# A change to a kernel

A Trainium2 kernel in raw Bass. Each change is traced through the code before it is run; then its result is given, and at the end why.

## The inputs

From the reference program:

~~~python
D_MODEL = 1024
BATCH = 1
SEQ = 512
DEPTH = 2
GRID_W = 64
CTX_LEN = 256
BRANCH_W = D_MODEL // 2
N_BRANCH = 3
M_HEADS = 4
M_DV = BRANCH_W // M_HEADS
M_DQK = M_DV // 2
M_CHUNK = 128
M_INIT = -1e30
POOL_GROUPS = 4
POOL_GC = BRANCH_W // POOL_GROUPS
POOL_WINDOWS = (2, 4, 8, 16)
NA_HEADS = 8
NA_DH = BRANCH_W // NA_HEADS
NA_KH = 8
NA_KW = 16
N_EXPERTS = 16
EXPERT_FF = D_MODEL
EC_FACTOR = 2
ROPE_BASE = 10000.0
RMS_EPS = 1e-6
N_MOD = 6
SPLIT_SIZES = (M_HEADS * M_DQK, M_HEADS * M_DQK, M_HEADS * M_DV, M_HEADS * M_DV, 4 * M_HEADS,
               POOL_GROUPS * POOL_GC, NA_HEADS * NA_DH, NA_HEADS * NA_DH, NA_HEADS * NA_DH,
               N_BRANCH * D_MODEL)
PROJ_W = sum(SPLIT_SIZES)
kernel_name = 'hybrid_mlstm_pool_natten_ecmoe_dit'
_drawn_inputs = setup_inputs
def setup_inputs(seed: int = 0) -> dict:
    key = jax.random.key(seed)
    ks = jax.random.split(key, 20)
    f32 = jnp.float32
    def nrm(k, shape, scale):
        return jax.random.normal(k, shape, f32) * scale
    D = D_MODEL
    lin = jnp.linspace(3.0, 6.0, M_HEADS, dtype=f32)
    gb_base = jnp.zeros((4, M_HEADS), f32).at[1].set(lin).at[3].set(lin)
    return {
        'x': nrm(ks[0], (BATCH, SEQ, D), 1.0),
        'c': nrm(ks[1], (BATCH, D), 1.0),
        'ctx': nrm(ks[2], (BATCH, CTX_LEN, D), 1.0),
        'c_ctx': nrm(ks[3], (D,), 1.0),
        'norm_gain': 1.0 + nrm(ks[4], (DEPTH, 4, D), 0.05),
        'ada_w': nrm(ks[5], (DEPTH, D, N_MOD * D), 0.5 * D ** -0.5),
        'ada_b': nrm(ks[6], (DEPTH, N_MOD * D), 0.02),
        'w_in': nrm(ks[7], (DEPTH, D, PROJ_W), D ** -0.5),
        'mlstm_gate_bias': gb_base[None] + nrm(ks[8], (DEPTH, 4, M_HEADS), 0.1),
        'pool_w': nrm(ks[9], (DEPTH, POOL_GROUPS, POOL_GC, POOL_GC), POOL_GC ** -0.5),
        'pool_scale': 1.0 + nrm(ks[10], (DEPTH, BRANCH_W), 0.1),
        'na_rpb': nrm(ks[11], (DEPTH, NA_HEADS, 2 * NA_KH - 1, 2 * NA_KW - 1), 0.1),
        'w_branch': nrm(ks[12], (DEPTH, N_BRANCH, BRANCH_W, D), BRANCH_W ** -0.5),
        'w_out': nrm(ks[13], (DEPTH, D, D), D ** -0.5),
        'router_w': nrm(ks[14], (DEPTH, D, N_EXPERTS), D ** -0.5),
        'w_gate': nrm(ks[15], (DEPTH, N_EXPERTS, D, EXPERT_FF), D ** -0.5),
        'w_up': nrm(ks[16], (DEPTH, N_EXPERTS, D, EXPERT_FF), D ** -0.5),
        'w_down': nrm(ks[17], (DEPTH, N_EXPERTS, EXPERT_FF, D), EXPERT_FF ** -0.5),
    }
def setup_inputs(seed=0):
    import zlib
    import numpy as np
    out = dict(_drawn_inputs(seed))
    spreads = {}
    factors = {'na_rpb': 3.789}
    for name, (base, spread) in spreads.items():
        noise = np.random.default_rng([zlib.crc32(name.encode()), seed]).standard_normal(out[name].shape)
        drawn = base * np.exp(spread * noise) if base else spread * noise
        out[name] = __import__('jax').numpy.asarray(drawn.astype(out[name].dtype))
    for name, factor in factors.items():
        out[name] = (out[name] * factor).astype(out[name].dtype)
    return out
~~~

## The kernel

This version passes the check below. Parts that the changes do not touch are left out, as marked.

~~~python
import concourse.bass as bass
from concourse import mybir
from contextlib import ExitStack
F32 = mybir.dt.float32
F32R = mybir.dt.float32r
U32 = mybir.dt.uint32
ALU = mybir.AluOpType
ACT = mybir.ActivationFunctionType
AX = mybir.AxisListType
D, S, CTX, DEPTH = 1024, 512, 256, 2
TOK = S + CTX
P = 128
KD = D // P
LT, CT = S // P, CTX // P
NT = LT + CT
# ... lines 16 to 19 left out
GW, ROWS = 64, 8
NB, QC, KC = 4, 16, 32
KSTART = [0, 8, 24, 32]
WINDOWS = (2, 4, 8, 16)
NE, FF = 16, 1024
# ... lines 25 to 28 left out
RPW = 64
LCOL, CCOL = 8, 8 + S + 8
CI, CU, CL, CMF, CMB, CNM, CED, CCOS, CSIN, CSEL = 0, 128, 256, 384, 512, 640, 768, 832, 1088, 1344
CW = 1360
# ... lines 33 to 57 left out
        for part, pos in enumerate((tk // GW, tk % GW)):
# ... lines 59 to 64 left out
def build(nc, A, out):
    ctx = ExitStack()
    with ctx:
# ... lines 68 to 70 left out
        def sem(name):
            if name not in made:
                made[name] = ctx.enter_context(nc.semaphore(name))
            return made[name]
# ... lines 75 to 84 left out
        zone = sb("zone", ZW)
# ... lines 86 to 95 left out
        cst = sb("cst", CW)
        ones = sb("ones", P)
# ... lines 98 to 100 left out
        def cut(area, off, pattern=None, width=None, parts=P, **k):
            ap = area[0:parts, off:off + width]
            return ap.rearrange(pattern, **k) if pattern else ap
# ... lines 104 to 119 left out
        ident = cst[:, CI:CI + P]
# ... lines 121 to 123 left out
        def sm(width, pattern=None, **k):
            o = at[0]
            at[0] += width
            assert at[0] <= 3440
            return cut(small, o, pattern, width, **k)
# ... lines 129 to 135 left out
        def cS(l, i):
            return modc[l][:, 24 * i:24 * i + 8, :]
        ss, ssx, rstd = sm(NT), sm(NT), sm(NT)
        rw = sm(KD * NE, "p (k n) -> p k n", k=KD)
        held = [x_raw[:, 4096:5120], x_raw[:, 5120:6144], cst[:, 128:1152], small[:, at[0]:at[0] + 1024]]
        gw = sm(KD * 32, "p (k n) -> p k n", k=KD)
        gbias = sm(16)
        gates = sm(NT * 16)
        def g64(n):
            return [sm(64, "p (r c) -> p r c", r=2) for _ in range(n)]
        lf, ga, gt1, mprev, mlast, amax, ucol, xp2 = g64(8)
        xpa = sm(192, "p (x r c) -> p x r c", x=3, r=2)
        xp0, xp1, xp3 = xpa[:, 0], xpa[:, 1], xpa[:, 2]
        dec2 = sm(24, "p (r c g) -> p r c g", r=2, c=NT)
        amx = sm(1)
        rden, dn = sm(4), sm(4)
        mx8 = sm(8)
# ... lines 153 to 158 stand in the diff
        rwA = [sm(KD * 32, "p (k n) -> p k n", k=KD) for _ in range(2)]
# ... lines 160 to 165 stand in the diff
        qk_tm = cut(zone, 9216, "p (c n) -> p c n", 3072, c=NT)
        hsum = cut(zone, 12288, "p (c n) -> p c n", 3072, c=NT)
        o = Z0
        v_ext = cut(zone, o, "p (c h n) -> p c h n", 3096, c=NT, h=MH); o += 3096
# ... lines 170 to 174 left out
        gTs, cm, uS = [cut(zone, o + P * i, None, P, parts=64) for i in range(3)]; o += 1024
# ... lines 176 to 209 left out
        ytmp = cut(zone, 6144, None, 1024)
        yjunk = cut(zone, 8192, None, 1024)
        xst = [cut(zone, at_, None, 1024) for at_ in (11264, 14336)]
        xT = [cut(zone, at_, "p (k t) -> p k t", 1024, k=KD) for at_ in (7168, 21504)]
# ... lines 214 to 222 stand in the diff
        gidx = cut(zone, 26700, None, NE + 2).bitcast(U32)
        icur = cut(zone, 26720, None, 1).bitcast(U32)
        twide = cut(zone, 26100, "p (x g n) -> p x g n", 512, parts=2 * NE, x=2, g=2)
        gval = cut(zone, 26722, "p (g e) -> p g e", 2 * NE, g=2)
        sidx = cut(zone, 26754, "p (g e) -> p g e", 2 * NE, g=2).bitcast(U32)
        gcur = cut(zone, 26786, None, 2)
        iprev = cut(zone, 26788, None, 2).bitcast(U32)
# ... lines 230 to 233 left out
        lrow = cut(zone, 26710, None, 1).bitcast(U32)
# ... lines 235 to 248 left out
        idxf, idx1 = cut(zone, 26620, None, NE), cut(zone, 26640, None, 1)
# ... lines 250 to 254 left out
        pidx = cut(zone, 26700, None, 8).bitcast(U32)
# ... lines 256 to 261 left out
        def bank(j):
            return PS[j // 2][:, (j % 2) * 512:(j % 2) * 512 + 512]
# ... lines 264 to 271 left out
        def add(key, src, slot, pat, **k):
# ... lines 273 to 307 left out
        SPLITS = [(name, half) for name in ("qk", "v", "o", "kn", "qn", "vn", "pu") for half in HALVES.get(name, (0, 1))] \
# ... lines 309 to 329 left out
        def streams(l):
            return [(0, 0, S)] + ([(1, S, CTX)] if l == 0 else [])
        def br_hi(b):
            return br_up[:, b] if b < 2 else br_lo[:, 0]
        def both():
            return [(0, 0, S), (1, S, CTX)]
        def near_rows(l):
            return l > 0
        SETS = [[(0, 0, 64, 2, 0), (1, 64, 32, 4, 512)], [(0, 0, 64, 2, 0)]]
        nslot = [96, 64]
# ... lines 340 to 347 stand in the diff
        def end_dve(l, name):
            return len(END_DVE) * l + END_DVE.index(name) + 1
        def end_act(l, name):
            return len(END_ACT) * l + END_ACT.index(name) + 1
        def gate_pe(l, name):
            return len(GATE_PE) * l + GATE_PE.index(name) + 1
        def gate_dve(l, name):
            return len(GATE_DVE) * l + GATE_DVE.index(name) + 1
        N1_PS = ((0, 1, 2, 3, 0, 1, 2, 3), (0, 1, 2, 3, 1, 2, 3, 2))
        QK_BANKS, V_BANKS = (0, 1, 2, 3, 4, 5), (6, 0, 1, 2, 3, 4)
        def first_visit(r, c):
            return (FW.index(c) < BWD.index(c)) == (r == 0)
        def scan_outputs(l):
            return [(r, (FW, BWD)[r][st]) for st in range(6) for r in range(2) if (FW, BWD)[r][st] < nt(l)]
        def att_steps(l):
            st = [("L", hg, b, 2 * hg + i) for hg in range(2) for b in range(NB) for i in range(2)]
# ... lines 364 to 370 left out
        def _(pe):
            mm, tr = nc.tensor.matmul, nc.tensor.transpose
            def unit(key):
                src, slot, count, _, _ = units[key]
# ... lines 375 to 378 left out
            def split_unit(l, *key):
                pe.wait_ge(sem("w_lo"), l * NSP + SPLITS.index(key) + 1)
# ... lines 381 to 411 left out
            for l in range(DEPTH):
# ... lines 413 to 460 left out
                def gate_weights():
                    pe.wait_ge(sem("gw_in"), 48 * (l + 1))
                    for n, (src, k) in enumerate([(src, k) for src in (hi_r, lo_r) for k in range(KD)]):
                        q = k % 4
                        for _, t0, tw in both():
                            i = mm(PS[3][32 * q:32 * q + 32, t0:t0 + tw], gw[:, k, :], src[:, k, t0:t0 + tw].bitcast(F32),
                                   start=(n < 4), stop=(n >= 12), skip_group_check=True)
                    i.then_inc(sem("narrow"), 1)
# ... lines 469 to 479 stand in the diff
                    mm(b7[:, 96:120], tri_f, lf[:, 0, 0:24], start=True, stop=True)
                    mm(b7[:, 120:144], tri_b, lf[:, 1, 0:24], start=True, stop=True)
                    mm(b7[:, 144:192], ones[:, :], lf[:, :, 0:24], start=True, stop=True).then_inc(sem("gate_pe"), 1)
                def gate_rows():
                    pe.wait_ge(sem("gate_dve"), gate_dve(l, "ga"))
                    tr(b7[0:64, 192:320], ga.rearrange("p r c -> p (r c)"), ident).then_inc(sem("gate_pe"), 1)
                def maxima_back():
                    pe.wait_ge(sem("gate_dve"), gate_dve(l, "cm"))
                    mm(b7[:, 320:384], amx[0:64, 0:1].to_broadcast([64, P]), ident[0:64, 0:64], start=True, stop=True)
                    tr(b7[:, 384:448], cm, ident[0:64, 0:64]).then_inc(sem("gate_pe"), 1)
                def u_rows():
                    pe.wait_ge(sem("gate_dve"), gate_dve(l, "gexp"))
                    tr(b7[0:64, 192:320], ucol.rearrange("p r c -> p (r c)"), ident).then_inc(sem("gate_pe"), 1)
# ... lines 493 to 554 left out
                def state_terms(n):
                    st, r = n // 2, n % 2
# ... lines 557 to 572 left out
                for n in range(12):
                    st, r = n // 2, n % 2
# ... lines 575 to 686 left out
                def values(n):
# ... lines 688 to 695 left out
                    b7 = bank(6 + grp % 2)
# ... lines 697 to 746 left out
                def gate_products(n):
                    q = n // 2
                    w = [x(1 + q % 2, ring_r).rearrange("p (k n) -> p k n", k=KD) for x in (unit_hi, unit_lo)]
                    pe.wait_ge(sem("w_lo"), l * NSP + SPLITS.index(("bg", q)) + 1)
# ... lines 751 to 755 left out
                    if n == 3 * KD - 1:
                        i.then_inc(sem("end_pe"), 1)
# ... lines 758 to 771 left out
                for n in range(3 * KD):
# ... lines 773 to 780 left out
                    if f % 2 == 0:
                        pe.wait_ge(sem("w_lo"), l * NSP + SPLITS.index(("wb", q)) + 1)
# ... lines 783 to 795 left out
                def x_cols(t):
# ... lines 797 to 800 left out
                    for k in range(KD):
                        i = tr(PS[2][:, k * P:(k + 1) * P], x_sb[:, t, k * P:(k + 1) * P], ident)
                    i.then_inc(sem("x_T"), 1)
                def route(t):
# ... lines 805 to 808 left out
                    for k in range(KD):
                        q = k % 4
                        i = mm(bank(6)[32 * q:32 * q + 32, 0:P], rwA[t // LT][:, k, :], xT[t % 2][:, k, :],
                               start=(k < 4), stop=(k >= 4), skip_group_check=True)
                    i.then_inc(sem("route"), 1)
# ... lines 814 to 826 stand in the diff
                    pe.wait_ge(sem(("mg_free", "mg_sg")[t]), l * PER["mg_free"] + 23)
                    out_part(t, 0, range(KD - 1))
                pe.wait_ge(sem("wa_lo"), wa(l, None))
                for t in range(2):
# ... lines 831 to 834 left out
                n_t = nt(l)
                for t in range(2, n_t):
# ... lines 837 to 843 left out
                        x_cols(1)
                        out_part(t, 1, range(4))
                        route(0)
                        out_part(t, 1, range(4, KD)).then_inc(sem("y"), 1)
# ... lines 848 to 853 stand in the diff
                        out_part(t, 1, range(KD)).then_inc(sem("y"), 1)
# ... lines 855 to 869 stand in the diff
                    for k in range(KD):
                        i = mm(PS[2 + s][:, k * P:(k + 1) * P], cG[1][:, k, s:s + 1].to_broadcast([P, P]), ident,
                               start=True, stop=True)
                    i.then_inc(sem("end_pe"), 1)
                ns = nslot[l]
                if not first:
                    pe.wait_ge(sem("early_in"), 32 * (l + 1) + 48)
# ... lines 877 to 887 stand in the diff
                        return xe[0:ns, 512 * (k // 4) + k % 4:512 * (k // 4) + 512:4]
                    return xe[0:ns, k * P:(k + 1) * P]
                def gather_T(e, add_):
                    pe.wait_ge(sem("xe_in"), l * PER["xe_in"] + 16 * e + 16 * (1 + add_))
                    pe.sem_inc(sem("turn"), 1)
                    for k in range(KD):
                        i = tr(PS[0][:, k * 128:k * 128 + ns], rows_of(k), ident[0:ns, 0:ns])
                    i.then_inc(sem("xe_T"), 1)
                if not first:
                    pe.wait_ge(sem("icur"), PER["icur"] + 2)
# ... lines 898 to 903 left out
                def in_half(s, gi, rows=None):
                    w = rows or [slot_ap(s)[:, k * D:(k + 1) * D] for k in range(4)]
                    _, c0, M, G, _ = SETS[l][gi]
# ... lines 907 to 915 left out
                def out_half(s, gi, at_=None):
                    w = (slot_ap(s) if at_ is None else at_).rearrange("p (k n) -> p k n", k=4)
                    _, _, M, G, _ = SETS[l][gi]
# ... lines 919 to 925 left out
                def place(e, t):
                    pe.wait_ge(sem("oh_add"), 4 * e + (t + 1))
                    pe.sem_inc(sem("turn"), 1)
# ... lines 929 to 940 left out
                def expert(e, hot, turns=(None, None)):
                    pe.wait_ge(sem("xeT"), l * PER["xeT"] + e + 1)
                    for s in (0, 2):
                        if s == 2 and hot and turns[0]:
                            pair_T(turns[0])
                        if s == 2:
                            pe.wait_ge(sem("ytm"), l * PER["ytm"] + e + 1)
                            pe.sem_inc(sem("turn"), 1)
                            if hot:
                                pe.wait_ge(sem("oh"), e + 1)
                                pe.sem_inc(sem("turn"), 1)
                        for half in range(2):
# ... lines 953 to 955 left out
                            if not use_held:
                                unit_in(e, s + half)
                                pe.sem_inc(sem("turn"), 1)
# ... lines 959 to 978 left out
                    if first:
                        gather_T(e, 1)
                        pe.wait_ge(sem("hid_c"), e + 2)
                        pe.sem_inc(sem("turn"), 1)
# ... lines 983 to 986 left out
                    pe.sem_inc(sem("turn"), 1)
                    for s in (4, 5):
                        pe.wait_ge(w_ready(s), e * 16 + 16 * (moe_base[l][s] + 1))
                        pe.sem_inc(sem("turn"), 1)
# ... lines 991 to 993 left out
                    if first:
                        pe.wait_ge(sem("hidC"), e + 1)
                        pe.sem_inc(sem("turn"), 1)
                        for s in (4, 5):
                            out_half(s, 1).then_inc(sem("unit_done"), 1)
                def last_expert(e):
# ... lines 1000 to 1032 left out
                    mm(bank(6)[:, 0:1], both_halves, ssx[:, 0:1], start=True, stop=True).then_inc(sem("fix_pe"), 1)
# ... lines 1034 to 1043 left out
        def _(act):
            A_ = nc.scalar.activation
            n_link = [0]
            def link(ins):
                n_link[0] += 1
                ins.then_inc(sem("act_link"), 1)
                act.wait_ge(sem("act_link"), n_link[0])
            def split(l, h):
                _, slot, count, _, _ = units[(l,) + SPLITS[h]]
# ... lines 1053 to 1057 left out
            act.dma_start(cst[:, :], A["tables"]).then_inc(sem("const_in"), 16)
            for l in range(DEPTH):
# ... lines 1060 to 1064 left out
                for r0, r1, src in rows:
                    act.dma_start(stage[l][r0:r1, :], src).then_inc(sem("stage_in"), 16)
            for l in range(DEPTH):
# ... lines 1068 to 1111 left out
                A_(part, PS[3][:, 0:TOK], ACT.Copy).then_inc(sem("part"), 1)
                def u_load(u):
                    r, c = outs[u]
                    st = (FW, BWD)[r].index(c)
                    src = u_dram[l][32 * r + 4 * st:32 * r + 4 * st + 4, :].rearrange("(o h) t -> o (h t)", o=1)
                    act.dma_start(U[u % 3], src.to_broadcast([P, 512])).then_inc(sem(f"U_in{u % 3}"), 16)
# ... lines 1118 to 1144 left out
                def decays(u):
                    r, c = outs[u]
                    st = (FW, BWD)[r].index(c)
# ... lines 1148 to 1167 left out
                def squares(c):
                    act.wait_ge(sem("m_hs"), l * PER["m_hs"] + summed.index(c) + 1)
# ... lines 1170 to 1296 left out
                for n in range(3 * KD):
# ... lines 1298 to 1301 left out
                    if n == 3 * KD - 1:
                        act.wait_ge(sem("end_pe"), end_pe(l, "h_used"))
# ... lines 1304 to 1319 left out
                for t in WA_ORDER[:1 + nt(l)]:
                    if t is None:
                        act.wait_ge(sem("end_dve"), end_dve(l, "acc7"))
# ... lines 1323 to 1334 left out
                def x_scaled(t):
                    act.wait_ge(sem("rstx"), l * PER["rstx"] + t + 1)
                    if t >= 2:
                        act.wait_ge(sem(f"xn_out{t % 2}"), l * PER["xn_out"] + 16 * (t // 2))
                    A_(xst[t % 2], x_sb[:, t, :], ACT.Copy, scale=rstx[:, t:t + 1]).then_inc(sem("xst"), 1)
# ... lines 1340 to 1353 left out
                n_t = nt(l)
                for t in range(n_t):
# ... lines 1356 to 1364 left out
                    if t < n_t - 1:
                        x_square(t)
                    if t:
                        x_scaled(t - 1)
                x_half(n_t - 1)
# ... lines 1370 to 1378 stand in the diff
                i.then_inc(sem("end_act"), 1)
                ns = nslot[l]
                act.drain().then_inc(sem("ytm"), 1)
                def act_expert(e, turn=None):
# ... lines 1383 to 1438 left out
        def _(dve):
            V = nc.vector
            n_link = [0]
            def link(ins):
                n_link[0] += 1
                ins.then_inc(sem("dve_link"), 1)
                dve.wait_ge(sem("dve_link"), n_link[0])
            def ada_cols(l, g, b):
                dve.wait_ge(sem("ada_T"), 3 * l + g + 1)
                src = bank(b).rearrange("p (u q m) -> p u q m", u=4, q=4)[:, :, :, 0:2]
                V.tensor_tensor(modc[l][:, 16 * g:16 * g + 16, :].rearrange("p (q u) s -> p u q s", u=4), src,
                                pcol[l][:, 48 + 16 * g:64 + 16 * g].rearrange("p (q u) -> p u q", u=4)
                                .unsqueeze(3).to_broadcast([P, 4, 4, 2]), ALU.add).then_inc(sem("ada_read"), 1)
# ... lines 1452 to 1483 left out
            V.memset(rw, 0.0).then_inc(sem("set_up"), 1)
# ... lines 1485 to 1487 left out
            V.memset(ones[:, :], 1.0).then_inc(sem("set_up"), 1)
            dve.wait_ge(sem("const_in"), 16)
            for l in range(DEPTH):
                first = l == 0
                if first:
# ... lines 1493 to 1498 left out
                    dve.sem_inc(sem("set_up"), 1)
                def row_scaled(t):
# ... lines 1501 to 1503 left out
                    if t % 2:
                        V.tensor_scalar(xn[:, t, :], x_sb[:, t, :], rstd[:, t:t + 1], None, ALU.mult).then_inc(sem("n1_dve"), 1)
# ... lines 1506 to 1517 left out
                dve.sem_inc(sem("n1_dve"), 1)
# ... lines 1519 to 1524 left out
                for k in range(KD):
                    dve.wait_ge(sem("n1_T"), l * KD + k + 1)
                    V.tensor_scalar(PS[N1_PS[l][k]][:, S:TOK], PS[N1_PS[l][k]][:, S:TOK], cA[0][:, k, 1:2], cS(l, 0)[:, k, 1:2],
                                    ALU.mult, ALU.add).then_inc(sem("n1_colC"), 1)
# ... lines 1529 to 1536 left out
                b7 = bank(7)
# ... lines 1538 to 1549 left out
                V.tensor_tensor(lf[:, :, 0:24], lf[:, :, 0:24], gt1[:, :, 0:24], ALU.subtract).then_inc(sem("gate_dve"), 1)
# ... lines 1551 to 1578 left out
                V.tensor_copy(uS, b7[0:64, 192:320]).then_inc(sem("gate_dve"), 1)
                for t in range(LT):
# ... lines 1581 to 1593 left out
                    V.tensor_tensor(qk_tm[:, t, :], t_rope[0], t_rope[1], ALU.add).then_inc(sem("rope"), 1)
# ... lines 1595 to 1608 left out
                for n in range(12):
                    st, r = n // 2, n % 2
# ... lines 1611 to 1659 left out
                def fin(grp):
                    kind, hg, b, _ = steps[grp * 2]
                    dve.wait_ge(sem("a_B"), l * PER["a_B"] + grp + 1)
                    src, mul = bank(6 + grp % 2)[:, 0:256], rowB[grp % 2]
                    if kind == "L":
                        dst = brT[:, 2, 2 * hg:2 * hg + 2, 0:S].rearrange("p f (r b q) -> p f r b q", r=ROWS, b=NB)[:, :, :, b, ::-1]
                        src, mul = [x.rearrange("p (f r q) -> p f r q", f=2, r=ROWS) for x in (src, mul)]
                    else:
                        dst = brT[:, 2, 2 * hg:2 * hg + 2, S + b * P:S + (b + 1) * P]
                        src, mul = [x.rearrange("p (f q) -> p f q", f=2) for x in (src, mul)]
                    V.tensor_tensor(dst, src, mul, ALU.mult).then_inc(sem("a_fin"), 1)
                def maxima(n):
                    for q in range(2):
# ... lines 1673 to 1675 left out
                        if steps[n][0] == "L":
# ... lines 1677 to 1680 left out
                            V.tensor_reduce(nmx[:, x:x + 1], sp_, AX.X, ALU.max, negate=True).then_inc(sem("a_max"), 1)
# ... lines 1682 to 1690 left out
                maxima(0)
                maxima(1)
                out_gain(l, 0)
                in_scale(l, 1)
                out_gain(l, 1)
# ... lines 1696 to 1701 stand in the diff
                for n in range(len(steps)):
                    lo = 0 if steps[n][0] == "L" else 256
                    dve.wait_ge(sem("a_tr"), l * PER["a_tr"] + 2 * n + 2)
                    if n >= 2:
# ... lines 1706 to 1720 left out
                for n, gi in enumerate(POOL_ORDER):
                    w = WINDOWS[gi]
                    dve.wait_ge(sem("pu"), l * PER["pu"] + n + 1)
                    src, dst, step = pu, pA, 1
                    while step < w:
                        link(V.tensor_tensor(dst[:, gi, 0:PADW + 1 - 2 * step], src[:, gi, 0:PADW + 1 - 2 * step],
                                             src[:, gi, step:PADW + 1 - step], ALU.add))
                        src, dst, step = dst, (pB, pA)[dst is pB], 2 * step
# ... lines 1729 to 1743 left out
                def acc_lo(t):
                    dve.wait_ge(sem("wa_hi"), wa(l, t))
                    cols = slice(t * P, (t + 1) * P)
                    V.tensor_tensor(acc_r[:, 0:KD - 1, cols], acc[:, 0:KD - 1, cols], hi_r[:, 0:KD - 1, cols].bitcast(F32),
                                    ALU.subtract).then_inc(sem("wa_lo"), 1)
                for k in range(KB):
                    branch_lo(0, k)
                for n in range(3 * KD):
# ... lines 1752 to 1757 left out
                    dst = sg[f % 2] if bi else acc[:, f]
                    V.tensor_tensor(dst[:, 0:TW(l)], sg[f % 2][:, 0:TW(l)], PS[(f % 2) * 2][:, 0:TW(l)],
                                    ALU.mult).then_inc(sem("mg_free"), 1)
# ... lines 1761 to 1763 left out
                V.tensor_tensor(acc[:, KD - 1, 0:TW(l)], acc[:, KD - 1, 0:TW(l)], sg[1][:, 0:TW(l)], ALU.add)\
                    .then_inc(sem("end_dve"), 1)
                dve.wait_ge(sem("wa_hi"), wa(l, None))
                V.tensor_tensor(acc_r[:, KD - 1, 0:TW(l)], acc[:, KD - 1, 0:TW(l)], hi_r[:, KD - 1, 0:TW(l)].bitcast(F32),
                                ALU.subtract).then_inc(sem("wa_lo"), 1)
# ... lines 1769 to 1775 left out
                dve.wait_ge(sem("x_back"), l * PER["x_back"] + 48 + 16 * len(streams(l)))
# ... lines 1777 to 1810 left out
                n_t = nt(l)
                logits(n_t - 2)
                x_half(n_t - 1)
                x_root(n_t - 1)
                link(logits(n_t - 1))
# ... lines 1816 to 1822 stand in the diff
                V.tensor_tensor(aexp[:, 0:n_t], lgs[:, 0:n_t], asum[:, 0:n_t].unsqueeze(2).to_broadcast([P, n_t, NE]), ALU.subtract)\
                    .then_inc(sem("end_dve"), 1)
                dve.wait_ge(sem("end_act"), end_act(l, "aexp"))
                link(V.tensor_reduce(asum[:, 0:n_t], aexp[:, 0:n_t], AX.X, ALU.add))
                link(V.reciprocal(arec[:, 0:n_t], asum[:, 0:n_t]))
                for s, t0, cnt in streams(l):
                    a, b = t0 // P, (t0 + cnt) // P
                    i = V.tensor_tensor(affn[:, 0:b - a, NE * s:NE * s + NE], aexp[:, a:b],
# ... lines 1831 to 1855 stand in the diff
                    for j in range(G):
                        i = V.tensor_scalar(wv[:, 1, g, j], tif[:, 0:M], float(G) if first else 1.0,
# ... lines 1858 to 1884 stand in the diff
                    link(i)
                    V.tensor_copy(lrow, lrow_f)
                eA, eS = (mxA, mxS) if near_rows(l) else (cA[1], cS(l, 1))
                def modulate(ps):
                    for s, c0, cw in [(0, 0, 64)] + ([(1, 64, 32)] if first else []):
                        V.tensor_tensor(xeT[:, :, c0:c0 + cw], ps[:, :, c0:c0 + cw],
                                        eA[:, :, s:s + 1].to_broadcast([P, KD, cw]), ALU.mult)
                    dve.drain()
                    for s, c0, cw in [(0, 0, 64)] + ([(1, 64, 32)] if first else []):
                        i = V.tensor_tensor(xeT[:, :, c0:c0 + cw], xeT[:, :, c0:c0 + cw],
                                            eS[:, :, s:s + 1].to_broadcast([P, KD, cw]), ALU.add)
# ... lines 1896 to 1901 left out
                if first:
                    V.tensor_copy(icur[0:ns, :], gidx[0:ns, 1:2]).then_inc(sem("icur"), 1)
# ... lines 1904 to 1916 left out
                def expert(e, col, hot, ps, ready=None):
# ... lines 1918 to 1923 left out
                    else:
                        dve.wait_ge(sem("ytm"), l * PER["ytm"] + e + 1)
                        V.tensor_copy(gcur[:, 0:1], gval[:, 0, col]).then_inc(sem("iprev"), 1)
# ... lines 1927 to 1934 left out
                    V.tensor_tensor(hidm[:, 0:512], gsil[:, 0:512], bank(3), ALU.mult).then_inc(sem("hid"), 1)
                    if first:
# ... lines 1937 to 1943 left out
                        V.tensor_copy(icur[0:ns, :], gidx[0:ns, bass.ds(e + 2, 1)]).then_inc(sem("icur"), 1)
                    else:
# ... lines 1946 to 1951 left out
                        if ready is not None:
                            dve.wait_ge(sem("xp_a"), ready)
                            dve.sem_inc(sem("turn"), 1)
# ... lines 1955 to 1959 left out
                else:
# ... lines 1961 to 1989 left out
                    V.tensor_tensor(hidm[:, 0:512], gsil[:, 0:512], bank(3), ALU.mult).then_inc(sem("hid"), 1)
# ... lines 1991 to 2001 left out
                    V.scalar_tensor_tensor(y15, bank(3), gcur[:, 0:1], sum15, ALU.mult, ALU.add).then_inc(sem("fix_dve"), 1)
# ... lines 2003 to 2007 left out
                    V.scalar_tensor_tensor(x15, g15, rstd[:, LT:LT + 1], x15, ALU.mult, ALU.add).then_inc(sem("fix_dve"), 1)
        @block.gpsimd
        def _(pool):
            G = nc.gpsimd
# ... lines 2012 to 2025 left out
            for l in range(DEPTH):
# ... lines 2027 to 2039 left out
                def weighted(n):
                    st, r = n // 2, n % 2
                    if n >= 2:
                        pool.wait_ge(sem("m_kv"), l * PER["m_kv"] + n - 1)
                    G.tensor_tensor(vws[n % 2], v_ext[:, (FW, BWD)[r][st]], xp1[:, r, 4 * st:4 * st + 4].unsqueeze(2)
                                    .to_broadcast([P, MH, 129]), ALU.mult).then_inc(sem("m_vw"), 1)
# ... lines 2046 to 2088 left out
                def split_branch(q):
                    pool.wait_ge(sem("w_hi"), l * (NSP - 2) + SPLITS.index(("wb", q)) - 1)
# ... lines 2091 to 2107 left out
                if near_rows(l):
                    pool.wait_ge(sem("end_dve"), end_dve(l, "scale2"))
# ... lines 2110 to 2118 left out
                ns = nslot[l]
                for x in range(2):
                    pool.wait_ge(sem(f"xn_out{x}"), l * PER["xn_out"] + 8 * nt(l))
                pool.wait_ge(sem("end_dve"), end_dve(l, "icur0"))
                if first:
                    pool.wait_ge(sem("fills_in"), 16 * NT)
                def gather():
                    G.indirect_dma_start(xe[0:ns, :], None, xn_dram[l][0:TW(l), :],
                                         bass.IndirectOffsetOnAxis(ap=icur[0:ns, 0:1], axis=0)).then_inc(sem("xe_in"), 16)
                gather()
                if not first:
                    pool.wait_ge(sem("icur"), l * PER["icur"] + 1)
                    for p, room in enumerate(pairs):
                        G.indirect_dma_start(room, None, xn_dram[l][0:TW(l), :],
                                             bass.IndirectOffsetOnAxis(ap=pidx[:, p:p + 1], axis=0)).then_inc(sem("xq_in" if p else "xp_in"), 16)
# ... lines 2134 to 2148 left out
                pool.wait_ge(sem("icur"), 1)
                gather()
                with pool.Fori(0, NE) as e:
                    pool.wait_ge(sem("icur"), l * PER["icur"] + e + 2)
                    pool.sem_inc(sem("turn"), 1)
                    gather()
                    if first:
                        pool.wait_ge(sem("iprev"), e + 1)
                        pool.wait_ge(sem("ytm"), e + 2)
                        pool.sem_inc(sem("turn"), 1)
                        for g, (_, _, M, parts, c) in enumerate(SETS[l]):
                            W = D // parts
                            G.indirect_dma_start(moe_dram[g].rearrange("t (j n) -> (t j) n", n=W),
                                                 bass.IndirectOffsetOnAxis(ap=iprev[:, g:g + 1], axis=0),
                                                 ytm[:, c:c + W], None, compute_op=ALU.add).then_inc(sem(("y_lat", "y_ctx")[g]), 16)
                        for x in ("y_lat", "y_ctx"):
                            pool.wait_ge(sem(x), 16 * e + 16)
                            pool.sem_inc(sem("turn"), 1)
                        pool.sem_inc(sem("ig_free"), 1)
                pool.wait_ge(sem("xe_in"), (l + 1) * PER["xe_in"])
        @block.sync
        def _(sp):
            last = [None] * 6
            def load(key):
                src, slot, count, _, _ = units[key]
# ... lines 2174 to 2176 left out
                dst = slot_ap(slot)[:, 0:nk * src.shape[2]]
                sp.dma_start(dst.rearrange("p (k n) -> p k n", k=nk), src).then_inc(w_ready(slot), 16)
                last[slot] = released[key]
            for l in range(DEPTH):
# ... lines 2181 to 2199 left out
                def load_vectors(l):
                    sp.wait_ge(sem("set_up"), 1)
                    sp.dma_start(gw[:, :, 0:16], w_in[l][:, C_G:C_G + 16].rearrange("(k p) n -> p k n", p=P)).then_inc(sem("gw_in"), 16)
                    sp.dma_start(rw[:, :, 0:NE], A["router_w"][l].rearrange("(k p) n -> p k n", p=P)).then_inc(sem("gw_in"), 16)
# ... lines 2204 to 2246 left out
                sp.dma_start(grow_y.rearrange("p d s -> p (d s)"), g_dram[l].rearrange("d s -> (d s)").unsqueeze(0).to_broadcast([P, 2 * D])).then_inc(sem("x_back"), 16)
# ... lines 2248 to 2304 left out
                def refill(e, n=6, s0=0):
                    for s in range(s0, n):
                        sp.wait_ge(sem("unit_done"), l * PER["unit_done"] + 6 * e + (s - 5))
                        sp.sem_inc(sem("turn"), 1)
# ... lines 2309 to 2338 left out
def kernel(**inputs):
# ... lines 2340 to 2345 left out
    wide = np.zeros(rpb.shape[:3] + (RPW,), rpb.dtype)
# ... lines 2347 to 2356 left out
~~~

## The check

Each version is built for the chip and then run in the instruction-level simulator with its race detector on. The run must end, and the outputs must be finite and agree with the reference within bounds. A version can fail by a data race, a semaphore race, a deadlock, NaN or inf, wrong values, a read of memory that it has not written, or a refusal by the build. The simulator fills memory that was never written with NaN and refuses most reads of bytes that still belong to an earlier tile. The race detector takes semaphore waits and drains, with what follows from them, as order. Queue order serves between TensorE's matmuls and transposes, except in the row-tile case below; on another engine it does not order a compute instruction's write after an earlier compute instruction's read, whatever the distance. It also counts as data races, when nothing orders them, two engines on one PSUM bank and 32-partition quadrant, reads included; two matmuls from different row tiles of one tiling mode into one bank and quadrant; and two Pool instructions in which different Q7 cores both read or both write the same 16 partitions, the cores being counted from each operand's start partition. A wait on an engine's compute instruction covers its earlier compute instructions. Most reads of SBUF or PSUM bytes last written under another tensor's name are refused, padding included.

## Change 1, to the kernel above

~~~diff
--- before.py
+++ after.py
@@ -153,6 +153,7 @@
         nmx = sm(4)
         mxA, mxS = [sm(16, "p (k s) -> p k s", k=KD) for _ in range(2)]
         rsum = sm(4)
+        crow = sm(2 * NE)
         rrec = sm(4)
         hss, hrr = sm(4 * NT), sm(4 * NT)
         epsc = sm(1)
@@ -160,6 +161,7 @@
         rstx = sm(NT)
         lgs = sm(NT * NE, "p (t e) -> p t e", t=NT)
         affn = sm(2 * LT * NE, "p (t e) -> p t e", t=LT)
+        shifted = affn.rearrange("p t e -> p (t e)").rearrange("p (k e) -> p k e", k=KD)
         part = cut(zone, 28976, None, TOK)
         brT = cut(zone, 6144, "p (b k t) -> p b k t", 9216, b=3, k=KB)
         Z0 = 15360
@@ -214,9 +216,14 @@
         lg4 = [cut(zone, 22528 + P * i, None, P) for i in range(2)]
         xn = cut(zone, 12288, "p (t d) -> p t d", 6144, t=NT)
         junk = cut(zone, 24600, None, 1024)
-        affT = cut(zone, 24740, None, S, parts=128)
-        tv = cut(zone, 25500, None, 16, parts=128)
-        ti = cut(zone, 25600, None, 16, parts=128).bitcast(U32)
+        HALF = S // 2
+        affT = cut(zone, 24740, None, HALF, parts=128)
+        tv = cut(zone, 25000, None, 32, parts=128)
+        ti = cut(zone, 25040, None, 32, parts=128).bitcast(U32)
+        list_v = cut(zone, 25080, "p (x m) -> p x m", 128, parts=2 * NE, x=2)
+        list_i = cut(zone, 25210, "p (x m) -> p x m", 128, parts=2 * NE, x=2)
+        of_a = cut(zone, 25340, None, 64, parts=2 * NE)
+        diff = cut(zone, 25410, None, 64, parts=2 * NE)
         top_v = cut(zone, 25520, None, 64, parts=2 * NE)
         tif = cut(zone, 25680, None, 96, parts=2 * NE)
         idx_f = cut(zone, 25780, None, NE)
@@ -340,8 +347,8 @@
         FW, BWD = [4, 5, 0, 1, 2, 3], [5, 4, 3, 2, 1, 0]
         GATE_PE = ("gsel", "gsum", "gT", "gbc", "uT")
         GATE_DVE = ("fabs", "lf", "ga", "cm", "gexp", "uS")
-        END_PE = ("h_used", "crow_mm", "afftr", "grow0", "grow1", "toptr")
-        END_DVE = ("scale2", "acc7", "asub", "aff", "affT", "top", "icur0")
+        END_PE = ("h_used", "crow_mm", "afftr", "grow0", "grow1", "toptr", "widetr")
+        END_DVE = ("scale2", "acc7", "asub", "aff", "affT", "top", "icur0", "wide")
         END_ACT = ("aexp", "growS1")
         def end_pe(l, name):
             return len(END_PE) * l + END_PE.index(name) + 1
@@ -469,11 +476,10 @@
                 b7 = bank(7)
                 def select_gates():
                     pe.wait_ge(sem("part"), l + 1)
-                    for r in range(2):
-                        for st in range(6):
-                            c = (FW, BWD)[r][st]
-                            i = mm(b7[:, r * 48 + st * 8:r * 48 + st * 8 + 8], part[:, c * P:(c + 1) * P],
-                                   cst[:, CSEL + 8 * r:CSEL + 8 * r + 8], start=True, stop=True)
+                    for c in range(NT):
+                        at_f, at_b = 8 * FW.index(c), 48 + 8 * BWD.index(c)
+                        both_ways = b7[:, at_f:at_f + 2 * (at_b - at_f)].rearrange("p (r x) -> p r x", r=2)[:, :, 0:8]
+                        i = mm(both_ways, part[:, c * P:(c + 1) * P], cst[:, CSEL:CSEL + 16], start=True, stop=True)
                     i.then_inc(sem("gate_pe"), 1)
                 def gate_sums():
                     pe.wait_ge(sem("gate_dve"), gate_dve(l, "lf"))
@@ -814,13 +820,10 @@
                 def sums(t):
                     pe.wait_ge(sem("lg4"), l * PER["lg4"] + t + 1)
                     mm(bank(7)[:, t * NE:(t + 1) * NE], lg4[t % 2], cst[:, CSEL:CSEL + NE], start=True, stop=True)                        .then_inc(sem("logit"), 1)
-                def shift_rows(s):
+                def shift_rows():
                     pe.wait_ge(sem("end_dve"), end_dve(l, "scale2"))
-                    for k in range(KD):
-                        i = mm(bank(0)[:, s * NE:(s + 1) * NE], cS(l, 1)[:, k, s:s + 1].to_broadcast([P, P]), rw[:, k, :],
-                               start=(k == 0), stop=(k == KD - 1))
-                    if s == len(streams(l)) - 1:
-                        i.then_inc(sem("end_pe"), 1)
+                    w = NE * len(streams(l))
+                    mm(bank(7)[:, NT * NE:NT * NE + w], ones[:, :], crow[:, 0:w], start=True, stop=True).then_inc(sem("end_pe"), 1)
                 pe.wait_ge(sem("wo_lo0"), 2 * l + 2)
                 for t in range(2):
                     pe.wait_ge(sem("wa_lo"), wa(l, t))
@@ -848,6 +851,7 @@
                     else:
                         out_part(t, 0, range(KD))
                         if t == 3:
+                            shift_rows()
                             sums(0)
                         sums(t - 2)
                         x_cols(t - 1)
@@ -855,15 +859,13 @@
                     route(t - 1)
                 released[l, "wout", 1] = ("y", l * PER["y"] + n_t)
                 sums(n_t - 2)
-                shift_rows(0)
                 x_cols(n_t - 1)
-                if len(streams(l)) > 1:
-                    shift_rows(1)
                 route(n_t - 1)
                 sums(n_t - 1)
                 pe.wait_ge(sem("end_dve"), end_dve(l, "aff"))
                 for t in range(LT):
-                    i = tr(bank(7)[0:2 * NE, t * P:(t + 1) * P], affn[:, t, :], ident)
+                    r0 = 2 * NE * (t // 2)
+                    i = mm(bank(7)[r0:r0 + 2 * NE, t % 2 * P:(t % 2 + 1) * P], affn[:, t, :], ident, start=True, stop=True)
                 i.then_inc(sem("end_pe"), 1)
                 pe.wait_ge(sem("end_dve"), end_dve(l, "affT"))
                 for s in range(2):
@@ -877,11 +879,12 @@
                 keep_busy(3, 4)
                 pe.wait_ge(sem("end_dve"), end_dve(l, "top"))
                 pair = ident[0:2 * NE, 0:2 * NE]
-                tr(bank(1)[0:ns, 0:2 * NE], tif[:, 0:ns], pair)
+                tr(bank(1)[0:ns, 0:2 * NE], tif[:, 0:ns], pair).then_inc(sem("end_pe"), 1)
+                pe.wait_ge(sem("end_dve"), end_dve(l, "wide"))
                 for x in range(2):
                     for g in range(len(SETS[l])):
                         c = (1 + 2 * x + g) * 2 * NE
-                        i = tr(bank(1)[:, c:c + 2 * NE], twide[:, x, g, :], pair)
+                        i = tr(bank(2)[:, c:c + 2 * NE], twide[:, x, g, :], pair)
                 i.then_inc(sem("end_pe"), 1)
                 def rows_of(k):
                     if near_rows(l):
@@ -1370,9 +1373,12 @@
                 x_square(n_t - 1)
                 quarters(n_t - 1)
                 A_(amx, epsc, ACT.Exp)
-                x_scaled(n_t - 1)
+                if not first:
+                    x_scaled(n_t - 1)
                 act.wait_ge(sem("end_dve"), end_dve(l, "asub"))
                 A_(aexp[:, 0:nt(l)], aexp[:, 0:nt(l)], ACT.Exp).then_inc(sem("end_act"), 1)
+                if first:
+                    x_scaled(n_t - 1)
                 for s in range(len(streams(l))):
                     act.wait_ge(sem("end_pe"), end_pe(l, ("grow0", "grow1")[s]))
                     i = A_(grow[:, s, :], PS[2 + s][:, :], ACT.Copy)
@@ -1696,6 +1702,9 @@
                 for s, _, _ in streams(l):
                     i = V.tensor_tensor(rwA[s][:, :, 0:NE], rw, cA[1][:, :, s:s + 1].to_broadcast([P, KD, NE]), ALU.mult)
                 link(i)
+                for s, _, _ in streams(l):
+                    link(V.tensor_tensor(shifted, rw, cS(l, 1)[:, :, s:s + 1].to_broadcast([P, KD, NE]), ALU.mult))
+                    link(V.tensor_reduce(crow[:, s * NE:(s + 1) * NE], shifted.rearrange("p k e -> p e k"), AX.X, ALU.add))
                 dve.sem_inc(sem("end_dve"), 1)
                 for i in range(2):
                     dve.wait_ge(sem(f"v_out{i}"), 32 * l + 32)
@@ -1816,7 +1825,7 @@
                 dve.wait_ge(sem("end_pe"), end_pe(l, "crow_mm"))
                 for s, t0, cnt in streams(l):
                     a, b = t0 // P, (t0 + cnt) // P
-                    i = V.tensor_tensor(lgs[:, a:b], lgs[:, a:b], bank(0)[:, s * NE:(s + 1) * NE].unsqueeze(1)
+                    i = V.tensor_tensor(lgs[:, a:b], lgs[:, a:b], bank(7)[:, (NT + s) * NE:(NT + s + 1) * NE].unsqueeze(1)
                                         .to_broadcast([P, b - a, NE]), ALU.add)
                 link(i)
                 link(V.tensor_reduce(asum[:, 0:n_t], lgs[:, 0:n_t], AX.X, ALU.max))
@@ -1831,25 +1840,45 @@
                                         arec[:, a:b].unsqueeze(2).to_broadcast([P, b - a, NE]), ALU.mult)
                 i.then_inc(sem("end_dve"), 1)
                 dve.wait_ge(sem("end_pe"), end_pe(l, "afftr"))
-                V.tensor_copy(affT[0:2 * NE], bank(7)[0:2 * NE, 0:S]).then_inc(sem("end_dve"), 1)
+                V.tensor_copy(affT[0:4 * NE], bank(7)[0:4 * NE, 0:HALF]).then_inc(sem("end_dve"), 1)
                 dve.wait_ge(sem("end_dve"), end_dve(l, "affT"))
                 for j in range(8):
-                    q, nq = 32 * (j % 4), 32 * ((j + 1) % 4)
-                    o8 = 8 * (j // 4)
-                    vals = tv[q:q + 32, o8:o8 + 8]
-                    link(V.max(vals, affT[q:q + 32]))
-                    if j % 4 == 3:
+                    q, nq = 64 * (j % 2), 64 * ((j + 1) % 2)
+                    o8 = 8 * (j // 2)
+                    vals = tv[q:q + 64, o8:o8 + 8]
+                    link(V.max(vals, affT[q:q + 64]))
+                    if j % 2:
                         V.max_index(ti[:, o8:o8 + 8], tv[:, o8:o8 + 8], affT)
                         dve.drain()
                     if j < 7:
-                        link(V.match_replace(affT[nq:nq + 32], vals, affT[q:q + 32], -1.0))
-                for q in range(4):
-                    for dst, src in ((top_v, tv), (tif[:, 0:64], ti)):
-                        i = V.tensor_copy(dst.rearrange("p (b q m) -> p b q m", b=2, q=4)[:, :, q, :],
-                                          src[32 * q:32 * q + 32, :].rearrange("p (b m) -> p b m", b=2))
-                link(i)
+                        link(V.match_replace(affT[nq:nq + 64], vals, affT[q:q + 64], -1.0))
+                def lists(dst, src):
+                    for q in range(2):
+                        for x in range(2):
+                            i = V.tensor_copy(dst[:, x].rearrange("p (b q m) -> p b q m", b=4, q=2)[:, :, q, :],
+                                              src[64 * q + 32 * x:64 * q + 32 * x + 32, :].rearrange("p (b m) -> p b m", b=4))
+                    return i
+                lists(list_v, tv)
+                link(lists(list_i, ti))
+                V.tensor_tensor(of_a, list_v[:, 0], list_v[:, 1, ::-1], ALU.is_ge)
+                link(V.scalar_tensor_tensor(diff, list_i[:, 0], float(HALF), list_i[:, 1, ::-1], ALU.subtract, ALU.subtract))
+                link(V.tensor_tensor(diff, diff, of_a, ALU.mult))
+                link(V.scalar_tensor_tensor(tif[:, 0:64], diff, float(HALF), list_i[:, 1, ::-1], ALU.add, ALU.add))
                 if first:
-                    V.tensor_copy(tif[:, 64:96], tif[:, 0:32])
+                    link(V.tensor_copy(tif[:, 64:96], tif[:, 0:32]))
+                dve.sem_inc(sem("end_dve"), 1)
+                link(V.tensor_tensor(top_v, list_v[:, 0], list_v[:, 1, ::-1], ALU.max))
+                ns = nslot[l]
+                dve.wait_ge(sem("end_pe"), end_pe(l, "toptr"))
+                if first:
+                    for s, c0, M, _, _ in SETS[l]:
+                        i = V.tensor_scalar(idx_f[c0:c0 + M, :], bank(1)[c0:c0 + M, NE * s:NE * s + NE], float(S * s), None, ALU.add)
+                    link(i)
+                    V.tensor_copy(icur[0:ns, :], idx_f[0:ns, 0:1]).then_inc(sem("end_dve"), 1)
+                    V.tensor_copy(gidx[0:ns, 0:NE], idx_f[0:ns, :])
+                    V.tensor_copy(gidx[0:ns, NE:NE + 2], idx_f[0:ns, 0:2])
+                else:
+                    V.tensor_copy(icur[0:ns, :], bank(1)[0:ns, 0:1]).then_inc(sem("end_dve"), 1)
                 for g, (s, c0, M, G, _) in enumerate(SETS[l]):
                     wv = twide.rearrange("p x g (j m) -> p x g j m", m=M)
                     V.tensor_copy(wv[:, 0, g], top_v[:, 0:M].unsqueeze(1).to_broadcast([2 * NE, G, M]))
@@ -1858,27 +1887,19 @@
                                             float(j) if first else 0.0, ALU.mult, ALU.add)
                 link(i)
                 dve.sem_inc(sem("end_dve"), 1)
-                dve.wait_ge(sem("end_pe"), end_pe(l, "toptr"))
-                ns = nslot[l]
+                dve.wait_ge(sem("end_pe"), end_pe(l, "widetr"))
                 if first:
-                    for s, c0, M, _, _ in SETS[l]:
-                        i = V.tensor_scalar(idx_f[c0:c0 + M, :], bank(1)[c0:c0 + M, NE * s:NE * s + NE], float(S * s), None, ALU.add)
+                    for g in range(len(SETS[l])):
+                        V.tensor_copy(gval[:, g, :], bank(2)[:, 32 + 48 * g:48 + 48 * g])
+                        i = V.tensor_copy(sidx[:, g, :], bank(2)[:, 96 + 48 * g:112 + 48 * g])
                     link(i)
-                    V.tensor_copy(gidx[0:ns, 0:NE], idx_f[0:ns, :])
-                    V.tensor_copy(gidx[0:ns, NE:NE + 2], bank(1)[0:ns, 0:2])
-                    for g in range(len(SETS[l])):
-                        V.tensor_copy(gval[:, g, :], bank(1)[:, 32 + 48 * g:48 + 48 * g])
-                        i = V.tensor_copy(sidx[:, g, :], bank(1)[:, 96 + 48 * g:112 + 48 * g])
-                    link(i)
-                    V.tensor_copy(icur[0:ns, :], gidx[0:ns, 0:1]).then_inc(sem("end_dve"), 1)
                 else:
-                    V.tensor_copy(icur[0:ns, :], bank(1)[0:ns, 96:97]).then_inc(sem("end_dve"), 1)
-                    V.tensor_copy(pidx[0:64, :], bank(1)[0:64, 97:112:2])
-                    V.tensor_copy(pidx[64:128, 0:7], bank(1)[64:128, 98:112:2])
-                    V.tensor_copy(pidx[64:128, 7:8], bank(1)[64:128, 96:97])
+                    V.tensor_copy(pidx[0:64, :], bank(2)[0:64, 97:112:2])
+                    V.tensor_copy(pidx[64:128, 0:7], bank(2)[64:128, 98:112:2])
+                    V.tensor_copy(pidx[64:128, 7:8], bank(2)[64:128, 96:97])
                     dve.drain().then_inc(sem("icur"), 1)
-                    V.tensor_copy(gval[:, 0, :], bank(1)[:, 32:48])
-                    V.tensor_copy(idxf, bank(1)[:, 96:112]).then_inc(sem("icur"), 1)
+                    V.tensor_copy(gval[:, 0, :], bank(2)[:, 32:48])
+                    V.tensor_copy(idxf, bank(2)[:, 96:112]).then_inc(sem("icur"), 1)
                     dve.drain()
                     for j in range(2):
                         i = V.tensor_scalar(lrow_f[64 * j:64 * j + 64, :], idxf[64 * j:64 * j + 64, NE - 1:NE], 2.0, float(j), ALU.mult, ALU.add)
~~~

### Trace

1. The hunks in order.
- `small`: adds `crow` (32 columns), and names `shifted`, a [128, 8, 16] view of `affn`.
- `zone`: `affT` narrows to 256 columns, `tv`/`ti` become 32 wide, and `list_v`, `list_i`, `of_a`, `diff` are new.
- `END_PE` gains "widetr" and `END_DVE` gains "wide", both last.
- `select_gates`: six matmuls with a split output replace twelve, in bank 7.
- `shift_rows`: one ones-matmul on `crow` into bank 7 columns 96:128, called at t == 3; the two old calls go.
- The affinity transposes become matmuls to rows 0:32 and 32:64 of bank 7.
- The index transpose stays in bank 1; the wide ones move to bank 2 behind "wide".
- ACT: `x_scaled(n_t - 1)` moves behind `aexp` in layer 0.
- DVE: builds `crow`, reads bank 7 for the shift, finds the top 64 per half and merges, issues `icur` early, and reads bank 2 afterwards.

2. Space. The `zone` ranges are affT 24740:24996, tv 25000:25032, ti 25040:25072, list_v 25080:25208, list_i 25210:25338, of_a 25340:25404, diff 25410:25474, top_v 25520:25584, tif 25680:25776. None overlap. All the new cuts lie below 25624, where `junk` ends, and the ACT junk writers at a layer's opening precede that layer's "aexp", which DVE awaits. `small` grows by 32 columns. Its total against 3440 cannot be formed. `held[3]` covers 1024 columns from before `gw`; 256+16+96+512+192 already passes 1024, so `crow` is outside it.

3. `select_gates`. FW = [4,5,0,1,2,3], BWD = [5,4,3,2,1,0].
- c=0: at_f 16, at_b 88, slice 16:160, r step 72; writes 16:24 and 88:96.
- c=3: 40 and 64, slice 40:88; writes 40:48 and 64:72.
- c=5: 8 and 48, slice 8:88.

These are the old places, and columns CSEL:CSEL+16 end at CW = 1360. Is a [P,2,8] output against a 16-column operand a mismatch? Element counts are equal, and `mm(b7[:, 144:192], ones[:, :], lf[:, :, 0:24]` pairs a flat side with a split one the other way round. Every matmul has start and stop over disjoint columns; by the Trainium skill's PSUM page `first_mm` clears bits, not data, so earlier results stay.

4. `crow`. `link(i)` after `rwA` covers all earlier DVE work, including the writes of `modc`. Each product and each reduce is linked, so stream 1 does not overwrite `shifted` early. "scale2" is raised after the last link. The ones-matmul gives the sum over p and k of cS*rw in every row, as before. In layer 1, `crow` is rewritten after DVE's layer-0 wait on "crow_mm", and `affn` after its wait on "afftr".

5. Bank 7 at t == 3. Could `shift_rows` meet a reader? The sigmoid of gate step 23 and its product precede "acc7", and PE has passed `wa_lo` for `wa(l, None)`. `fin` is earlier on DVE. The first logit read follows `sums(0)`, issued after this matmul. Both layers reach t == 3 (n_t is 6 or 4). Later `sums` clear bits only, so 96:128 keeps its data. DVE reads (NT+s)*16 = 96 and 112 after "crow_mm" and the last logit, and PE next writes bank 7 only after "aff". This closes.

6. `affn` contents. Layer 0 writes `affn[:, 0:4, 0:16]` and `affn[:, 0:2, 16:32]`. Cells `affn[:, 2:4, 16:32]` lie where `shifted` holds k = 5 and 7, but `V.memset(affn, -1.0)` sets them to -1.0 before the affinities are written. Can they displace context tokens? They are finite, -1.0. They land in rows 48:64, the second half. The context set takes positions i = 0..31, comparing A[i] with B[63-i], which is -1.0. A[31] is the 32nd of 256 softmax values over 16 experts, above the mean 1/16. A wins each comparison. In layer 1 the context rows are unused.

7. Affinity matmuls. lhsT is `affn[:, t, :]` (K=128, M=32), giving affn.T in fp32; t = 0,1 go to rows 0:32, columns 0:128 and 128:256; t = 2,3 to rows 32:64. All use full rows, so no different row tiles meet. The copy to `affT[0:64]` follows "afftr".

8. Top-k. j=0: q=0, nq=64, o8=0, maxima of rows 0:64, replaced copy into 64:128. j=1: q=64, maxima 9..16, `max_index` over 128 partitions while both versions stand, drain, then replace back into 0:64. j=4: q=0, o8=16. j=7: q=64, o8=24, drained, no replace. That is 8 rounds of 8, giving 64 per half. `lists` puts block (b, q) from partitions 64q+32x into half x at position 16b+8q: descending order. `tensor_copy` converts `ti` from U32.

9. Merge. max(A[i], B[63-i]) of two descending lists of 64 is the top 64 of the union, unsorted. All 64 latents are used, and values and indices share the order. Index: (iA-256-iB)*of_a + 256 + iB is iA for one, iB+256 for zero, exact in fp32. Each read of a fresh result follows a link; `of_a` is covered by the link on `diff`. `list_v` is covered by the link on `lists(list_i, ti)`.

10. Counts. The order of DVE increments is top (after tif), icur0, wide; PE's is toptr, widetr. DVE waits "toptr", which PE raises after "top"; PE waits "wide", then raises "widetr". No cycle. The `link(i)` before the "wide" increment orders it behind icur0.

11. Banks 1 and 2. DVE reads bank 1 while PE waits for "wide", which comes after those reads, so `gather_T` into PS[0] is safe. Wide columns: blocks 32, 64, 96, 128. `gval` reads 32:48 and 80:96, `sidx` 96:112 and 144:160: right rows. Layer 1 `pidx` reads 97:112:2 of block 96. Bank 2's earlier `out_part` readers are behind "aff", through "aexp" for ACT. Expert 0 waits `xeT`, made after the bank 2 reads in layer 0; layer 1 PE waits the second `icur` increment, behind its DVE reads. The body of `keep_busy` is left out.

12. Early `icur`. Pool after "icur0" needs only `icur`; `pidx` is behind `icur`, and `sidx` reaches it through `iprev`. `gidx` is written from linked `idx_f` and lies before the twide link, ahead of its first reader. In layer 1 `icur` now comes from bank 1 column 0, tif[0, p], the same value as twide with scale 1 and offset 0.

13. ACT move. `x_scaled(5)` writes xst[1] at 14336:15360 after `aexp`. Does anyone need it earlier? "asub" depends on logits, not on `xst`; Pool waits both `xn_out` counts before gathering. Its wait on `rstx` is met before "asub" by DVE order. "growS1" still covers it. Whether a weight load relied on the old position is in left-out lines.

14. Weighing. No fault follows from the printed lines. The riskiest new access is `shifted` over `affn`, closed by `V.memset(affn, -1.0)` in step 6; next is bank 7 in `shift_rows`, closed by `pe.wait_ge(sem("wa_lo"), wa(l, None))`. Remaining doubt is the `small` total and hidden users of `xst`. The forecast is a pass.

Verdict before the run: it passes the check (chance of passing: 83 in 100).

### Result

The version passed the check. It also gave the right result on a Trainium2 chip.

## Why change 1 passed

A near version failed with a data race:

~~~text
RaceCondition: Single-core race (core 0)
READ(zone) without proper synchronization with prior op WRITE(zone) which is DVE instruction #1155, but this READ is only synchronized with DVE instructions through #1154.
Prior Instruction I-12815 : DVE TensorTensor out=[dt.float32@zone_set+25520:[[32816, 32], [1, 64]]] in=[dt.float32@zone_set+25080:[[32816, 32], [1, 64]], dt.float32@zone_set+25207:[[32816, 32], [-1, 64]]] op=AluOpType.max 
Current Instruction I-12818 : DVE TensorCopy out=[dt.float32@zone_set+26100:[[32816, 32], [1, 128]]] in=[dt.float32@zone_set+25520:[[32816, 32], [0, 2], [1, 64]]] 
~~~

From that version to this one:

~~~diff
--- before.py
+++ after.py
@@ -1868,5 +1868,5 @@
                     link(V.tensor_copy(tif[:, 64:96], tif[:, 0:32]))
                 dve.sem_inc(sem("end_dve"), 1)
-                V.tensor_tensor(top_v, list_v[:, 0], list_v[:, 1, ::-1], ALU.max)
+                link(V.tensor_tensor(top_v, list_v[:, 0], list_v[:, 1, ::-1], ALU.max))
                 ns = nslot[l]
                 dve.wait_ge(sem("end_pe"), end_pe(l, "toptr"))
~~~

The line that matters is `link(V.tensor_tensor(top_v, list_v[:, 0], list_v[:, 1, ::-1], ALU.max))`. Its result is read by `V.tensor_copy(wv[:, 0, g], top_v[:, 0:M]...)`, on the same engine. `link` adds a semaphore increment to the instruction and makes DVE wait for it.

The near version differs only in lacking that `link`. Its message names the pair: I-12815 writes 25520 with `max` of 25080 and the reversed list ending at 25207. I-12818 copies 25520 to 26100. Order reached only through #1154, and the write is #1155.

Nothing else there orders the pair in layer 1. `dve.sem_inc(sem("end_dve"), 1)` for "top" precedes the maximum, so the wait on "toptr" does not cover it. The else branch has only the `icur` copy, without a wait on DVE. In layer 0 the `link(i)` after `idx_f` would cover the maximum, since a wait on an engine's compute instruction covers its earlier compute instructions. The small gap in instruction ids makes layer 1 likely.

The deciding rule is the check's and the message's: waits and drains give order, DVE queue order does not make this read safe. The Vector page likewise says that the pipeline DRAIN does not secure a same-engine read-after-write. It also reports that one intervening DVE op removed staleness, so harm from the near version on a chip is unclear; not run.

The trace in hindsight. The forecast was right. Step 9 came nearest, with "Each read of a fresh result follows a link", but it named only the links around `list_v`, `of_a` and `diff`. The link on `top_v`, the one the near run shows to be needed, was never named, and step 14 ranked `shifted` and `shift_rows` as riskiest instead. 

The pass settles the `small` total, since its `assert at[0] <= 3440` held, and in this run the hidden users of `xst`. Steps 5, 11 and 13 rested partly on left-out lines: the sigmoid's bank, the body of `keep_busy` and the weight loads. Step 6 rested on `V.memset(affn, -1.0)`, which is in left-out lines.

To carry over. When a merge of lists on DVE is split so that a result is computed after the last published increment, look for a `link` or drain between its write and its first DVE read in each layer's branch; a wait on another engine released earlier does not cover it.
